# A change to a kernel

A Trainium2 kernel in raw Bass. Each change is traced through the code before it is run; then its result is given, and at the end why.

## The inputs

From the reference program:

~~~python
D_MODEL = 1024
BATCH = 1
SEQ = 1024
DEPTH = 1
BRANCH_WIDTH = D_MODEL // 4
N_BRANCHES = 3
SB_HEADS = 4
SB_HEAD_DIM = BRANCH_WIDTH // SB_HEADS
SB_BLOCK = 128
HGRN_HEADS = 4
HGRN_HEAD_DIM = BRANCH_WIDTH // HGRN_HEADS
HGRN_EXP_CLIP = 60.0
GLA_HEADS = 4
GLA_VALUE_DIM = BRANCH_WIDTH // GLA_HEADS
GLA_KEY_DIM = GLA_VALUE_DIM // 2
GLA_KEY_WIDTH = GLA_HEADS * GLA_KEY_DIM
GLA_GATE_RANK = 16
GLA_TAU = 16.0
CHUNK = 64
NORM_EPS = 1e-5
DEEPNORM_ALPHA = (2 * DEPTH) ** 0.25
DEEPNORM_BETA = (8 * DEPTH) ** -0.25
IN_WIDTHS = (
    BRANCH_WIDTH, BRANCH_WIDTH, BRANCH_WIDTH, BRANCH_WIDTH,
    BRANCH_WIDTH, BRANCH_WIDTH, BRANCH_WIDTH, BRANCH_WIDTH,
    GLA_KEY_WIDTH, GLA_KEY_WIDTH, BRANCH_WIDTH, BRANCH_WIDTH,
    GLA_GATE_RANK,
    D_MODEL, D_MODEL, D_MODEL,
)
IN_SPLITS = tuple(int(s) for s in np.cumsum(IN_WIDTHS)[:-1])
IN_TOTAL = int(sum(IN_WIDTHS))
_first_inputs = first_inputs
_narrow_inputs = first_inputs
HEAD_DIM = 64
RWKV_HEADS = 16
def setup_inputs(seed=0):
    out = dict(first_inputs(seed))
    for name, value in second_inputs(seed + 1).items():
        if name != "x":
            out[name + "_2"] = value
    for name, value in third_inputs(seed + 2).items():
        if name != "x":
            out[name + "_3"] = value
    return out
def setup_inputs(seed=0):
    import zlib
    import numpy as np
    out = dict(_drawn_inputs(seed))
    spreads = {}
    factors = {}
    for name, (base, spread) in spreads.items():
        noise = np.random.default_rng([zlib.crc32(name.encode()), seed]).standard_normal(out[name].shape)
        drawn = base * np.exp(spread * noise) if base else spread * noise
        out[name] = __import__('jax').numpy.asarray(drawn.astype(out[name].dtype))
    for name, factor in factors.items():
        out[name] = (out[name] * factor).astype(out[name].dtype)
    return out
~~~

## The kernel

This version passes the check below. Parts that the changes do not touch are left out, as marked.

~~~python
import numpy as np
from contextlib import ExitStack
import concourse.bass as bass
from concourse import mybir
F32 = mybir.dt.float32
BF16 = mybir.dt.bfloat16
U8 = mybir.dt.uint8
F32R = mybir.dt.float32r
ALU = mybir.AluOpType
ACT = mybir.ActivationFunctionType
AX = mybir.AxisListType
class Queue:
# ... lines 13 to 16 left out
    def wait(self, *tokens):
        for t in tokens:
            if t is None:
                continue
            if isinstance(t, list):
                self.wait(*t)
                continue
            sem, name, value = t
            if self.seen.get(name, 0) < value:
                self.seen[name] = value
                self.eng.wait_ge(sem, value)
    def last(self):
        return (self.sem, self.name, self.n) if self.n else None
    def __call__(self, make, *tokens, sig=True):
        self.wait(*tokens)
        if self.linked:
            self.wait(self.last())
# ... lines 34 to 42 left out
        self.free = []
class Ring:
    def __init__(self, aps):
        self.slots = [Slot(a) for a in aps]
        self.n = 0
    @staticmethod
    def of(slots):
        r = Ring([])
        r.slots = list(slots)
        return r
    def take(self):
        s = self.slots[self.n % len(self.slots)]
        self.n += 1
        f, s.free = s.free, []
        return s, f
class Kern:
    def __init__(self, nc, ctx):
        self.nc, self.ctx = nc, ctx
# ... lines 61 to 65 left out
    def sem(self, name):
        self.nsem += 1
        n = f"{name}_{self.nsem}"
        return self.ctx.enter_context(self.nc.semaphore(n)), n
    def phase(self):
        nc = self.nc
        self.P = Queue(nc.tensor, *self.sem("pe"), False)
        self.V = Queue(nc.vector, *self.sem("dve"), True)
        self.S = Queue(nc.scalar, *self.sem("act"), True)
        self.G = Queue(nc.gpsimd, *self.sem("pool"), True)
        self.D = Queue(nc.sync, *self.sem("sp"), False)
    def fence(self):
# ... lines 78 to 81 left out
        toks = [q.last() for q in qs]
        for q in qs + [self.D]:
            q.wait(*toks)
        self.phase()
    def stored(self, token):
        self.stores[token[1]] = token
    def sb(self, stack, name, shape, dt=F32):
        self.names += 1
        return stack.enter_context(self.nc.sbuf_tensor(f"{name}_{self.names}", shape, dt))
    def dma(self, dst, src, *tokens, q=None, sem=None):
        q = q or self.D
        q.wait(*tokens)
        if sem is None:
            s, n = self.sem("dma")
            sem = [s, n, 0]
        sem[2] += 16
        q.eng.dma_start(dst, src).then_inc(sem[0], 16)
        return (sem[0], sem[1], sem[2])
class Weights:
    def __init__(self, K, stack, units, depth=3, width=1024):
        self.K, self.units, self.depth = K, units, depth
        self.buf = K.sb(stack, "wring", [128, depth, width])
        self.sems = [[*K.sem("w"), 0] for _ in range(depth)]
        self.rel = [None] * depth
        self.issued = 0
        self.n = 0
        self.tok = {}
    def pump(self):
        while self.issued < min(len(self.units), self.n + self.depth):
            i = self.issued
            s = i % self.depth
            self.tok[i] = self.K.dma(self.buf[:, s, 0:self.units[i].shape[-1]], self.units[i], self.rel[s], sem=self.sems[s])
            self.issued += 1
    def get(self):
        self.pump()
        i = self.n
        return self.buf[:, i % self.depth, :].rearrange("p (k c) -> p k c", c=128), self.tok[i]
    def done(self, token):
        self.rel[self.n % self.depth] = token
        self.n += 1
        self.pump()
# ... lines 123 to 130 left out
def split(K, x, high, low, *tokens):
    t = K.S(lambda: K.nc.scalar.activation(high, x, ACT.Copy), *tokens)
    return K.V(lambda: K.nc.vector.tensor_tensor(low, x, high.bitcast(F32), ALU.subtract), t)
def products(K, out, lhs, rhs, start, stop, *tokens, sig=False):
    (a, b), (c, d) = lhs, rhs
    mm = K.nc.tensor.matmul
    K.P(lambda: mm(out, a, c, start=start, stop=False), *tokens, sig=False)
    K.P(lambda: mm(out, b, c, start=False, stop=False), sig=False)
    return K.P(lambda: mm(out, a, d, start=False, stop=stop), sig=sig)
class SplitWeights:
    def __init__(self, K, stack, units, depth=2, width=1024):
        self.K, self.n = K, 0
        self.W = Weights(K, stack, units, depth, width)
        self.parts = K.sb(stack, "wparts", [128, 2, 2, width], F32R)
        self.tok = {}
        self.rel = [None, None]
        self.split(0)
    def split(self, i):
        W = self.W
        if i in self.tok or i >= len(W.units):
            return
        tok = W.get()[1]
        b = i % 2
        self.tok[i] = split(self.K, W.buf[:, i % W.depth, :], self.parts[:, b, 0, :], self.parts[:, b, 1, :],
                            tok, self.rel[b])
        W.done(self.tok[i])
    def get(self):
        i = self.n
        self.split(i)
        self.split(i + 1)
        view = lambda ap: ap.rearrange("p (k c) -> p k c", c=128)
        return (view(self.parts[:, i % 2, 0, :]), view(self.parts[:, i % 2, 1, :])), self.tok[i]
    def done(self, token):
        self.rel[self.n % 2] = token
        self.n += 1
def load_masks(K, stack, A, C):
    lm = K.sb(stack, "lm", [128, 1280], U8)
    with ExitStack() as st:
        wide = K.sb(st, "wide", [128, 1280])
        K.D.wait(K.V(lambda: K.nc.vector.tensor_copy(lm[:, :], wide[:, :]), K.dma(wide[:, :], A["lm"])))
    C.lmask = lm[:, 0:896].rearrange("p (l t) -> p l t", l=7)
    C.lm64 = lm[:, 896:1280].rearrange("p (l t) -> p l t", l=6)
def unit_T(K, W, xT, xtok, pair, free):
    w, tok = W.get()
    for k in range(8):
        for h in range(2):
            t = K.P(lambda: K.nc.tensor.matmul(pair[h], w[:, k, :], xT[:, k, 512 * h:512 * h + 512],
                                               start=(k == 0), stop=(k == 7)),
# ... lines 179 to 185 stand in the diff
    xn = K.sb(stack, "xn", [128, 4, 1024])
    for t in range(8):
        a = S(lambda: nc.scalar.activation(sq[:, :], h[:, t, :], ACT.Square, accum_out=ss[:, t:t + 1]), htok)
    b = V(lambda: nc.vector.tensor_scalar(ss[:, :], ss[:, :], 1.0 / 1024, eps, ALU.mult, ALU.add), a)
    b = S(lambda: nc.scalar.activation(ss[:, :], ss[:, :], ACT.Sqrt), b)
    r = V(lambda: nc.vector.reciprocal(ss[:, :], ss[:, :]), b)
    out = None
    tp = None
    for half in range(2):
        for j in range(4):
            t = 4 * half + j
            nt = V(lambda: nc.vector.tensor_scalar(xn[:, j, :], h[:, t, :], ss[:, t:t + 1], None, ALU.mult),
                   r, tp)
        for k in range(8):
            s, f = banks.take()
# ... lines 201 to 256 stand in the diff
        x = V(lambda: nc.vector.tensor_scalar(stat[:, :, 7], stat[:, :, 7], 1e-6, None, ALU.add))
        x = S(lambda: nc.scalar.activation(stat[:, :, 7], stat[:, :, 7], ACT.Sqrt), x)
        V(lambda: nc.vector.reciprocal(stat[:, :, 7], stat[:, :, 7]), x)
        for t in range(8):
            V(lambda: nc.vector.tensor_scalar(vn[:, t, :], vn[:, t, :], stat[:, t, 6:7], stat[:, t, 7:8],
                                              ALU.subtract, ALU.mult))
            V(lambda: nc.vector.tensor_tensor(vn[:, t, :], vn[:, t, :], lng, ALU.mult), t_g)
            vtok = V(lambda: nc.vector.tensor_tensor(vn[:, t, :], vn[:, t, :], lnb, ALU.add), t_g2)
        ufree = None
        for c in range(4):
            for kind in range(2):
                pair, fr = [], []
                for _ in range(2):
# ... lines 270 to 276 stand in the diff
                    pair[hh].free = [b]
            ug = V(lambda: nc.vector.tensor_tensor(u[:, 0, :], u[:, 0, :], u[:, 1, :], ALU.mult), b)
            for half in range(2):
                s, f = ring.take()
                for j in range(4):
                    t = 4 * half + j
                    a = P(lambda: nc.tensor.matmul(s.ap[:, 128 * j:128 * j + 128], vn[:, t, 128 * c:128 * c + 128],
                                                   ws[:, c, :], start=True, stop=True), vtok, t_ws, f, sig=(j == 3))
                o = mixT[:, c, 512 * half:512 * half + 512]
                bb = bs[:, 128 * c:128 * c + 128].unsqueeze(1).to_broadcast([128, 4, 128])
                b = V(lambda: nc.vector.tensor_tensor(o.rearrange("p (j q) -> p j q", j=4),
                                                      s.ap.rearrange("p (j q) -> p j q", j=4), bb, ALU.add),
# ... lines 289 to 310 stand in the diff
                    t = 2 * q + j
                    a = P(lambda: nc.tensor.matmul(s.ap[:, 256 * j:256 * j + 256], zT[:, 128 * t:128 * t + 128],
                                                   cd[:, :], start=True, stop=True), b, t_cd, f, sig=(j == 1))
                zz = S(lambda: nc.scalar.activation(Z[:, 0, 2 * q:2 * q + 2, :, :],
# ... lines 315 to 321 stand in the diff
            sc = z0[:, 0, :, :]
            V(lambda: nc.vector.tensor_tensor(sc[:, 0], z1[:, 5, 0], z1[:, 5, 1], ALU.add))
            V(lambda: nc.vector.tensor_tensor(sc[:, 1], z1[:, 5, 1], z1[:, 5, 0], ALU.subtract))
            V(lambda: nc.vector.tensor_scalar(z1[:, 5], sc, r2, None, ALU.mult))
            sc = z0[:, 1, :, :]
            V(lambda: nc.vector.tensor_copy(sc[:, 0], z1[:, 6, 1]))
            V(lambda: nc.vector.tensor_scalar(sc[:, 1], z1[:, 6, 0], -1.0, None, ALU.mult))
            V(lambda: nc.vector.tensor_copy(z1[:, 6], sc))
            V(lambda: nc.vector.tensor_tensor(sc[:, 0], z1[:, 7, 1], z1[:, 7, 0], ALU.subtract))
            V(lambda: nc.vector.tensor_tensor(sc[:, 1], z1[:, 7, 1], z1[:, 7, 0], ALU.add))
            V(lambda: nc.vector.tensor_scalar(z1[:, 7, 0], sc[:, 0], r2, None, ALU.mult))
            V(lambda: nc.vector.tensor_scalar(z1[:, 7, 1], sc[:, 1], -r2, None, ALU.mult))
            for hb in (0, 4):
                V(lambda: nc.vector.tensor_tensor(z0[:, hb:hb + 2], z1[:, hb:hb + 2], z1[:, hb + 2:hb + 4], ALU.add))
                V(lambda: nc.vector.tensor_tensor(z0[:, hb + 2:hb + 4], z1[:, hb:hb + 2], z1[:, hb + 2:hb + 4],
                                                  ALU.subtract))
                V(lambda: nc.vector.tensor_copy(z1[:, hb + 3, 0], z0[:, hb + 3, 1]))
                V(lambda: nc.vector.tensor_scalar(z1[:, hb + 3, 1], z0[:, hb + 3, 0], -1.0, None, ALU.mult))
            for hb in (0, 4):
                o = hb // 4
                V(lambda: nc.vector.tensor_tensor(Y[:, o], z0[:, hb], z0[:, hb + 1], ALU.add), yfree)
# ... lines 343 to 349 stand in the diff
                    v = 4 * half + j
                    for m in range(2):
                        a = P(lambda: nc.tensor.matmul(s.ap[:, 128 * j:128 * j + 128], Y[:, v, m, :], dft[:, v, m, :],
# ... lines 353 to 415 stand in the diff
        s, f = ring.take()
        pair.append(s)
        fr += f
    return pair, fr
def rows_steps(K, W, xT, xtok, ring, dst, c, out):
    nc = K.nc
    w, tok = W.get()
    for half in range(2):
        s, f = ring.take()
        for j in range(4):
            t = 4 * half + j
            for k in range(8):
                a = K.P(lambda: nc.tensor.matmul(s.ap[:, 128 * j:128 * j + 128], xT[:, k, 128 * t:128 * t + 128],
                                                 w[:, k, :], start=(k == 0), stop=(k == 7)),
                        tok, xtok, f, sig=(k == 7 and j == 3))
            if j % 2:
                yield
        vt = K.S(lambda: nc.scalar.activation(
            dst[:, 4 * half:4 * half + 4, 128 * c:128 * c + 128],
            s.ap.rearrange("p (j c) -> p j c", j=4), ACT.Copy), a)
        s.free = [vt]
# ... lines 437 to 439 left out
def project(K, W, xT, xtok, ring, out, name, evacuate, rows=128):
    pair, fr = take2(ring)
    w, tok = W.get()
    for k in range(8):
        for h in range(2):
            a = K.P(lambda: K.nc.tensor.matmul(pair[h].ap[0:rows, :], w[:, k, 0:rows],
                                               xT[:, k, 512 * h:512 * h + 512], start=(k == 0), stop=(k == 7)),
                    tok, xtok, fr, sig=(k == 7))
# ... lines 448 to 452 left out
        pair[h].free = [e]
    out[name] = e
    yield
def unit_to(K, W, xT, xtok, ring, out, name, dst, func, scale=1.0):
# ... lines 457 to 459 left out
def stick_breaking(K, C, ring, oring, p, q, k, vn, be, nb, wt, pr, yT, qk, vt, gt):
    nc, P, V, S = K.nc, K.P, K.V, K.S
    avr, tpr = [None, None], [None, None]
    work = [(h, i) for h in range(2) for i in range(8)]
    at = {}
# ... lines 465 to 483 left out
        at[n] = V(lambda: nc.vector.tensor_tensor(be[:, b, 0:L], be[:, b, 0:L], pr[:, b, 1:L + 1], ALU.mult))
# ... lines 485 to 504 left out
        at[n] = evs
# ... lines 506 to 532 left out
def recurrence(K, B, C, ring, nh, dk, q, k, lf, toks, V_n, vcol, vtok, yT, yi, gtok, gain):
    nc, P, V, S = K.nc, K.P, K.V, K.S
    V.wait(P.last(), S.last())
    S.wait(P.last(), V.last())
# ... lines 537 to 541 left out
    ct = V(lambda: nc.vector.tensor_tensor_scan(cum, C.reset, lf, 0.0, ALU.mult, ALU.add), toks)
    a4 = acc[:, 0:nh * 1024].rearrange("p (g j s) -> p g j s", j=4, s=128)
    xr = [None, None]
    for lev in range(-1, 7):
        if lev < 0:
            xt = toks
            left, right = k, q
        else:
            b = lev % 2
            X = Xs[:, b, :]
# ... lines 552 to 562 left out
            left = right = X
# ... lines 564 to 587 left out
    last = c3[:, :, 127:128]
# ... lines 589 to 596 left out
    for half in range(2):
# ... lines 598 to 603 left out
        s.free = [e]
# ... lines 605 to 619 left out
        s.free = [tokS]
# ... lines 621 to 639 left out
        s.free = [e]
# ... lines 641 to 651 left out
        for half in range(2):
# ... lines 653 to 663 left out
def log_sigmoid(K, E, src, stok, bias, dst):
    nc, V, S = K.nc, K.V, K.S
    for h in range(2):
        sl = slice(512 * h, 512 * h + 512)
        e = S(lambda: nc.scalar.activation(E[:, sl], src[h].ap, ACT.Identity, bias=bias), stok, V.last())
        src[h].free = src[h].free + [e]
    S(lambda: nc.scalar.activation(dst, E, ACT.Abs))
    S(lambda: nc.scalar.activation(dst, dst, ACT.Exp, scale=-1.0))
    e = S(lambda: nc.scalar.activation(dst, dst, ACT.Ln, bias=1.0))
    return V(lambda: nc.vector.scalar_tensor_tensor(dst, E, 0.0, dst, ALU.min, ALU.subtract), e)
class Bufs:
    pass
def run(gen):
    for _ in gen:
        pass
def block1(K, C, h, xT, xtok, A, banks):
    nc, P, V, S = K.nc, K.P, K.V, K.S
    ring = Ring(banks)
# ... lines 682 to 687 stand in the diff
        ct = K.dma(cols[:, :], A["c1"])
        hg, cg, cb, lbl = cols[:, 0:2], cols[:, 2:4], cols[:, 4:5], cols[:, 5:7]
        lb, oml, z1 = cols[:, 7:9], cols[:, 9:11], cols[:, 11:13]
        yT = K.sb(st, "yT", [128, 6, 1024])
        T = K.sb(st, "b1t", [128, 10, 1024])
        V(lambda: nc.vector.tensor_tensor(z1, lbl, lbl, ALU.subtract), ct)
        t = V.last()
        t = S(lambda: nc.scalar.activation(z1, z1, ACT.Exp), t)
        V(lambda: nc.vector.reciprocal(lb, z1), t)
        V(lambda: nc.vector.tensor_tensor(z1, z1, lb, ALU.mult))
        V(lambda: nc.vector.tensor_tensor(lb, z1, z1, ALU.subtract))
        lbt = V(lambda: nc.vector.tensor_scalar(oml, lb, -1.0, 1.0, ALU.mult, ALU.add))
        W = Weights(K, st, [A["w1"][i] for i in range(23)] + [A["wg"][i] for i in range(24)], width=1280)
        slots = [h[:, i, :] for i in range(8)] + [T[:, i, :] for i in range(10)]
        cells = lambda ap: ap.rearrange("p (t v) -> p t v", t=8)
        RF, RM = Ring.of(ring.slots[0:3]), Ring.of(ring.slots[3:8])
        def sb_units(p, q, k, v, out):
            yield from unit_to(K, W, xT, xtok, RF, out, "q", q, ACT.Copy, 0.125)
            yield from unit_to(K, W, xT, xtok, RF, out, "k", k, ACT.Copy)
# ... lines 707 to 709 left out
        def hgrn_units(p, q, kk, lf, v, out):
            pair, fr = take2(RF)
            w, tok = W.get()
# ... lines 713 to 719 left out
            for hh in range(2):
                e = S(lambda: nc.scalar.activation(kk[:, 512 * hh:512 * hh + 512], pair[hh].ap, ACT.Sigmoid,
                                                   scale=-1.0), a)
# ... lines 723 to 734 left out
        def gla_units(q, kk, lf, v, out):
# ... lines 736 to 742 left out
            S.wait(V.last())
            yield from project(K, W, xT, xtok, RF, out, "cr", lambda hh, ap, a: S(
                lambda: nc.scalar.activation(cr[:, 512 * hh:512 * hh + 512], ap[0:16, :], ACT.Copy), a), 16)
            pair, fr = take2(RF)
# ... lines 747 to 754 left out
        S.wait(ct)
        with ExitStack() as s3:
            pr = K.sb(s3, "pr", [128, 2, 1025])
            be, nb, wt = h[:, 0:2, :], h[:, 2:4, :], h[:, 4:6, :]
# ... lines 759 to 765 left out
            V.wait(P.last(), S.last())
            S.wait(P.last(), V.last())
# ... lines 768 to 772 left out
        B.sq = B.X.rearrange("p a n -> p (a n)")
# ... lines 774 to 781 left out
        V.wait(P.last(), S.last())
        S.wait(P.last(), V.last())
# ... lines 784 to 786 left out
        V.wait(P.last(), S.last())
        S.wait(P.last(), V.last())
# ... lines 789 to 791 left out
        with ExitStack() as s2:
            merged = K.sb(s2, "merged", [128, 8, 1024])
            sg = K.sb(s2, "sg", [128, 2, 1024])
            sgf = [None, None]
            def merge(br, ring):
                for d in range(8):
                    n = d % 2
                    pair, fr = take2(ring)
                    w, tok = W.get()
                    for k in range(8):
                        for hh in range(2):
                            a = P(lambda: nc.tensor.matmul(pair[hh].ap, w[:, k, :], xT[:, k, 512 * hh:512 * hh + 512],
                                                           start=(k == 0), stop=(k == 7)),
                                  tok, xtok, fr, sig=(k == 7))
# ... lines 806 to 811 left out
                    pair, fr = take2(ring)
# ... lines 813 to 827 left out
            P.wait(V.last())
# ... lines 829 to 831 left out
            wo, rows = T[:, 0:8, :], T[:, 8:10, :]
            ht = K.dma(h[:, :, :], A["x"], *free)
            wt = K.dma(wo, A["wo1"])
            rt = K.dma(rows, A["rows1"])
            P.wait(V.last())
# ... lines 837 to 840 left out
            for t in range(8):
                for hh in range(2):
                    s, f = ring.take()
                    for k in range(8):
                        a = P(lambda: nc.tensor.matmul(s.ap, merged[:, k, 128 * t:128 * t + 128],
                                                       wo[:, k, 512 * hh:512 * hh + 512], start=(k == 0), stop=(k == 7)),
                              mt, wt, f, sig=(k == 7))
# ... lines 848 to 864 left out
    for _ in range(n):
# ... lines 866 to 871 left out
    pair, fr = take2(ring)
    w, tok = W.get()
# ... lines 874 to 881 left out
def rwkv(K, C, W, xT, xtok, A, banks, st, cols, ctok):
    nc, P, V, S, G = K.nc, K.P, K.V, K.S, K.G
    RU, RG, RC, RY = Ring(banks[0:3]), Ring(banks[3:6]), Ring(banks[6:7]), Ring(banks[7:8])
    sb = lambda n, s, d=F32: K.sb(st, n, s, d)
# ... lines 886 to 895 left out
    sg = sb("sg2", [128, 1024])
# ... lines 897 to 900 left out
    D = sb("D", [128, 1024])
# ... lines 902 to 910 left out
    Y2 = sb("Y", [128, 2, 16, 64])
# ... lines 912 to 918 left out
    for q in (S, G, P):
        q.wait(z)
    V(lambda: nc.vector.tensor_scalar(omka, kac, -1.0, 1.0, ALU.mult, ALU.add), ctok)
    wt = K.dma(wup[:, :], A["wup2"])
# ... lines 923 to 939 left out
        pair, fr = take2(RU)
# ... lines 941 to 944 left out
    def evac(pair, a, dst, func, scale=1.0, bias=0.0, *toks):
# ... lines 946 to 967 left out
        vt = shift(*out[-1], muv[:, p:p + 1], vT[:, b, :], pf)
# ... lines 969 to 975 left out
        s.free = [t]
# ... lines 977 to 982 left out
        pair, a = both(wup[0:64, cs], lo[0:64, :], [wt, state["lo"]])
# ... lines 984 to 986 left out
        pair, a = both(wup[64:128, cs], lo[64:128, :], [wt, state["lo"]])
        at = evac(pair, a, av, ACT.Sigmoid, 1.0, a0[:, p:p + 1], state["tmpf"], ctok)
# ... lines 989 to 1014 left out
        pair, a = both(C.bd64, D, [td])
# ... lines 1016 to 1047 left out
        s.free = [e]
# ... lines 1049 to 1051 left out
        pt = state[("prep", p)]
# ... lines 1053 to 1077 left out
        nt = None
# ... lines 1079 to 1140 left out
            state["st"] = V(lambda: nc.vector.scalar_tensor_tensor(ST[:, j, :], w, pc[:, b, cc:cc + 1],
                                                                   zu[:, 2, :], ALU.mult, ALU.add), a, state["y"])
# ... lines 1143 to 1148 left out
        ys_.free = [e]
# ... lines 1150 to 1153 left out
    def finish(p):
        b = p % 2
        gate, fin = gf_[:, 0, :], gf_[:, 1, :]
        Y = Y2[:, b]
        pf1 = state["fin"]
        s16, q16 = ys[:, 0:16], ys[:, 16:32]
        bc = lambda x: x.unsqueeze(2).to_broadcast([128, 16, 64])
        V(lambda: nc.vector.tensor_reduce(s16, Y[:, :, :], AX.X, ALU.add), state["yev"])
        V(lambda: nc.vector.tensor_scalar(s16, s16, 1.0 / 64, None, ALU.mult))
        t = V(lambda: nc.vector.tensor_tensor(Y[:, :, :], Y[:, :, :], bc(s16), ALU.subtract))
        y1 = Y[:, :, :].rearrange("p c v -> p (c v)")
        t = S(lambda: nc.scalar.activation(fin[:, :], y1, ACT.Square), t, pf1)
        V(lambda: nc.vector.tensor_reduce(q16, fin[:, :].rearrange("p (c v) -> p c v", v=64), AX.X, ALU.add), t)
        t = V(lambda: nc.vector.tensor_scalar(q16, q16, 1.0 / 64, 64e-5, ALU.mult, ALU.add))
        t = S(lambda: nc.scalar.activation(q16, q16, ACT.Sqrt), t)
        V(lambda: nc.vector.reciprocal(q16, q16), t)
        yt = V(lambda: nc.vector.tensor_tensor(Y[:, :, :], Y[:, :, :], bc(q16), ALU.mult))
        out = []
        yield from unit_steps(K, W, xT, xtok, RU, out)
        pair, a = out[0]
        gt = evac(pair, a, gate, ACT.Silu, 1.0, 0.0, pf1)
        yield
        for half in range(2):
            s, f = RU.take()
            for c in range(8):
                a = tiles(s.ap[:, 64 * c:64 * c + 64], Y[:, 8 * half + c, :], C.stack, toks=[yt, f], sig=(c == 7))
            state["yfree"][b] = a
            sl = slice(512 * half, 512 * half + 512)
            e = S(lambda: nc.scalar.activation(fin[:, sl], s.ap, ACT.Identity, scale=lnw[:, p:p + 1],
                                               bias=lnb[:, p:p + 1]), a, V.last())
            s.free = [e]
            yield
            V(lambda: nc.vector.tensor_tensor(fin[:, sl], fin[:, sl], bon[:, p % 3, sl], ALU.add), e)
            e = V(lambda: nc.vector.tensor_tensor(fin[:, sl], fin[:, sl], gate[:, sl], ALU.mult), gt)
        d = K.dma(A["mix"][p], fin[:, :], e, sem=fsem[b])
        K.stored(d)
        state["fin"] = [e, d]
    fsem = [[*K.sem("fin"), 0] for _ in range(2)]
    run(prep_lo())
    run(prep(0))
    NP = 8
# ... lines 1195 to 1221 left out
def attention(K, C, W, xs, spare, xtok, A, banks, st):
    nc, P, V, S, G = K.nc, K.P, K.V, K.S, K.G
    RU, RS, RT, RO = Ring(banks[0:2]), Ring(banks[2:4]), Ring(banks[4:6]), Ring(banks[6:8])
    sb = lambda n, s, d=F32: K.sb(st, n, s, d)
# ... lines 1226 to 1265 left out
    def cell(x, pi, c, two=False):
# ... lines 1267 to 1287 left out
    def main(p):
        b = p % 2
        O, ml = O2[:, b], ml2[:, b]
        pt = state[("p", p)]
# ... lines 1292 to 1308 left out
        at = {}
# ... lines 1310 to 1320 left out
        def scores(i):
            pi, gg, h, c0, per, first, last = work[i]
# ... lines 1323 to 1326 left out
            parts = []
# ... lines 1328 to 1341 left out
            for j, (c, prev) in enumerate(parts):
                lo = w * j if (prev or pi == 2) else w * j + 128
                e = S(lambda: nc.scalar.activation(Pm[:, bb, lo:w * j + w], s.ap[:, lo:w * j + w],
                                                   ACT.Exp, bias=ml[:, 0, pi, h, c:c + 1],
                                                   accum_out=ml[:, 1, pi, h, c:c + 1]), t, state["pm"][bb],
# ... lines 1347 to 1349 left out
        def turn(i):
            pi, gg, h, c0, per, first, last = work[i]
            parts, e = at[i]
# ... lines 1353 to 1364 left out
            e = V(lambda: nc.vector.tensor_copy(PT[:, bb, 0:128 * nb], s.ap[:, 0:128 * nb]), a, state["pt"][bb])
            s.free = [e]
            at[i] = [blocks, e]
        def values(i):
            pi, gg, h, c0, per, first, last = work[i]
# ... lines 1370 to 1401 left out
    def tail(p):
# ... lines 1403 to 1405 left out
        done = state[("t", p)]
# ... lines 1407 to 1452 left out
        for x in range(4):
            sl = slice(256 * x, 256 * x + 256)
            V(lambda: nc.vector.reciprocal(den[:, sl], den[:, sl]))
            yield
        e = tt(O[:, 0, :], O[:, 0, :], den, ALU.mult)
        state["O"][b] = K.dma(A["mix"][8 + p], O[:, 0, :], e, sem=fsem)
        K.stored(state["O"][b])
        yield
    run(prep(0))
    for p in range(8):
        side = [tail(p - 1)] if p > 0 else []
        if p < 7:
            side.append(prep(p + 1))
        weave(main(p), *side)
    run(tail(7))
def block2(K, C, h, htok, xT, A, banks):
    nc = K.nc
    with ExitStack() as st:
        ring = Ring(banks)
# ... lines 1472 to 1478 stand in the diff
        K.D.wait(hs)
        for q in (K.P, K.V, K.S, K.G):
            q.wait(hs)
        return xtok
def block2_rest(K, C, hbuf, xT, A, banks):
    nc = K.nc
    with ExitStack() as st:
        with ExitStack() as s2:
            cols = K.sb(s2, "cols2", [128, 112])
            ct = K.dma(cols[:, 0:96], A["c2"])
            load_masks(K, s2, A, C)
            c2 = K.sb(s2, "c2c", [128, 1344])
            t = K.dma(c2[:, :], A["c2c"])
            for q in (K.P, K.V):
                q.wait(t)
            C.mAR, C.stack, C.reset64 = c2[:, 0:128], c2[:, 256:320], c2[:, 320:1344]
            W = Weights(K, s2, [A["w2u"][i] for i in range(33)])
            rwkv(K, C, W, xT, None, A, banks, s2, cols, ct)
            K.fence()
        K.V.wait(*K.stores.values())
        K.D.wait(*K.stores.values())
        with ExitStack() as s2:
            xs = K.sb(s2, "xs", [128, 2, 8, 1024], F32R)
            for k in range(8):
                xtok = split(K, xT[:, k, :], xs[:, 0, k, :], xs[:, 1, k, :])
            W = SplitWeights(K, s2, [A["w2u"][33 + i] for i in range(32)])
            attention(K, C, W, xs, xT, xtok, A, banks, s2)
            K.fence()
        for q in (K.P, K.V, K.S, K.D):
            q.wait(*K.stores.values())
def block2_out(K, C, h, xT, A, banks):
    nc, P, V, S = K.nc, K.P, K.V, K.S
    with ExitStack() as st:
        mix = K.sb(st, "mixs", [128, 2, 16, 1024], F32R)
        M = Weights(K, st, [A["mix"][i] for i in range(16)])
        W = SplitWeights(K, st, [A["wo2"][hh][:, k, :] for hh in range(2) for k in range(16)], 3, 512)
        t1 = K.dma(h[:, :, :], A["hs"])
        slots = Ring(banks).slots
        toks = {}
        for hh in range(2):
            for k in range(16):
                for i in (k, k + 1):
                    if i < 16 and i not in toks:
                        tok = M.get()[1]
# ... lines 1523 to 1525 left out
                for t in range(8):
                    sl = slice(128 * t, 128 * t + 128)
# ... lines 1528 to 1534 left out
                W.done(a)
        K.fence()
    P, V, S = K.P, K.V, K.S
    with ExitStack() as st:
        fw = K.sb(st, "fw", [128, 1024])
        ft = K.dma(fw[:, :], A["fw2"])
        ss = K.sb(st, "ssf", [128, 8])
        sq = K.sb(st, "sqf", [128, 1024])
        for t in range(8):
            a = S(lambda: nc.scalar.activation(sq[:, :], h[:, t, :], ACT.Square, accum_out=ss[:, t:t + 1]), e)
        b = V(lambda: nc.vector.tensor_scalar(ss[:, :], ss[:, :], 1.0 / 1024, 1e-5, ALU.mult, ALU.add), a)
        b = S(lambda: nc.scalar.activation(ss[:, :], ss[:, :], ACT.Sqrt), b)
        V(lambda: nc.vector.reciprocal(ss[:, :], ss[:, :]), b)
        for t in range(8):
            e = V(lambda: nc.vector.scalar_tensor_tensor(h[:, t, :], h[:, t, :], ss[:, t:t + 1], fw[:, :], ALU.mult,
                                                         ALU.mult), ft)
        K.fence()
    return e
class Consts:
# ... lines 1554 to 1565 stand in the diff
        q.wait(*toks)
    return C
def build_program(nc, A):
    with ExitStack() as ctx:
        K = Kern(nc, ctx)
        ps = ctx.enter_context(nc.psum_tensor("ps", [128, 8, 512], F32))
        K.fence_ps = ps[:, 7, :]
        banks = [ps[:, i, :] for i in range(8)]
        C = load_consts(K, ctx, A)
        with ExitStack() as s0:
            xT = K.sb(s0, "xT", [128, 8, 1024])
            t = K.dma(xT[:, :, :], A["xT"])
            with ExitStack() as s1:
                h = K.sb(s1, "h", [128, 8, 1024])
                e = block1(K, C, h, xT, t, A, banks)
                block2(K, C, h, None, xT, A, banks)
# ... lines 1582 to 1589 stand in the diff
def units(blocks):
    w = np.concatenate(blocks, axis=1)
    n = w.shape[1] // 128
    return np.ascontiguousarray(w.reshape(8, 128, n, 128).transpose(2, 1, 0, 3).reshape(n, 128, 1024))
def col(v):
    return np.ascontiguousarray(v.reshape(-1, 128).T)
def zeros(*shape):
    return np.zeros(shape, np.float32)
def consts():
    i=np.arange(128)
    A={}
    cc=np.zeros((128,768),np.float32)
    s=i[:,None]; t=i[None]
    cc[:,0:128]=np.eye(128)
    cc[:,128:256]=(t>=s)
    cc[:,256:384]=(t<s)
    cc[:,384:512]=(s//64==t//64)
    cc[:,512:768]=(s//32==np.arange(256)[None]//64)
# ... lines 1608 to 1617 left out
    mb=np.zeros((128,128+256*2+128),np.float32)
# ... lines 1619 to 1648 left out
def host2(I):
# ... lines 1650 to 1658 left out
    A={}
    A["w2u"]=units(L)
    mu=g("mu_shift")
    A["c2"]=np.ascontiguousarray(np.concatenate([np.zeros((128,8),np.float32)]+[col(g(n)) for n in ("w0","a0","k_k","k_a")]+[col(g("r_k").reshape(-1)),col(g("ln_x_w")),col(g("ln_x_b")),col(mu[:3072]),col(mu[3072:]),np.zeros((128,7),np.float32)],1))
    A["wup2"]=np.ascontiguousarray(np.concatenate([g("w_up"),g("a_up")],0))
    A["nw2"]=col(g("norm_w"))
    A["wo2"]=np.ascontiguousarray(g("w_out").reshape(16,128,2,512).transpose(2,1,0,3))
    A["fw2"]=bc(g("final_norm_w")[None])
    return A
def host3(I):
# ... lines 1669 to 1675 stand in the diff
    A["w3"]=units(cols)
    A["c3"]=np.ascontiguousarray(np.concatenate([I["pre_g_3"][0].reshape(8,128).T, I["b_f_3"][0].T, np.zeros((128,4),np.float32)],1))
    p=np.arange(128)[:,None]; uu=np.arange(128)[None]
    d=np.zeros((128,8,2,128))
    for vv in range(8):
        th=2*np.pi*(((8*uu+vv)*p)%1024)/1024
        d[:,vv,0]=np.cos(th);d[:,vv,1]=np.sin(th)
    A["d3"]=d.reshape(128,2048).astype(np.float32)
    A["rows3"]=np.stack([bc(I["ln_g_3"][0][None]),bc(I["ln_b_3"][0][None]),bc(I["b_s_3"][0].reshape(1,512))])
    A["ws3"]=np.ascontiguousarray(I["w_s_3"][0].transpose(2,0,1).reshape(128,512))
    th=2*np.pi*((p*uu)%128)/128
# ... lines 1687 to 1693 stand in the diff
    import concourse.bacc as bacc
    from concourse.bass_utils import run_bass_kernel_spmd
    I = {k: np.asarray(v) for k, v in inputs.items()}
    A = consts()
    A.update(host1(I))
    A.update(host2(I))
    A.update(host3(I))
    x = I["x"][0]
    A["x"] = np.ascontiguousarray(x.reshape(8, 128, 1024).transpose(1, 0, 2))
    A["xT"] = np.ascontiguousarray(x.T.reshape(8, 128, 1024).transpose(1, 0, 2))
# ... lines 1704 to 1714 left out
~~~

## The check

Each version is built for the chip and then run in the instruction-level simulator with its race detector on. The run must end, and the outputs must be finite and agree with the reference within bounds. A version can fail by a data race, a semaphore race, a deadlock, NaN or inf, wrong values, a read of memory that it has not written, or a refusal by the build. The simulator fills memory that was never written with NaN and refuses most reads of bytes that still belong to an earlier tile. The race detector takes semaphore waits and drains, with what follows from them, as order. Queue order serves between TensorE's matmuls and transposes, except in the row-tile case below; on another engine it does not order a compute instruction's write after an earlier compute instruction's read, whatever the distance. It also counts as data races, when nothing orders them, two engines on one PSUM bank and 32-partition quadrant, reads included; two matmuls from different row tiles of one tiling mode into one bank and quadrant; and two Pool instructions in which different Q7 cores both read or both write the same 16 partitions, the cores being counted from each operand's start partition. A wait on an engine's compute instruction covers its earlier compute instructions. Most reads of SBUF or PSUM bytes last written under another tensor's name are refused, padding included.

## Change 1, to the kernel above

~~~diff
--- before.py
+++ after.py
@@ -179,7 +179,7 @@
                     tok, xtok, free, sig=(k == 7 and h == 1))
     W.done(t)
     return t
-def rms_T(K, stack, h, htok, xT, xfree, gain, eps, ident, banks, off):
+def rms_T(K, stack, h, htok, xT, gain, eps, ident, banks, xs=None):
     nc, V, S, P = K.nc, K.V, K.S, K.P
     sq = K.sb(stack, "sq", [128, 1024])
     ss = K.sb(stack, "ss", [128, 8])
@@ -201,56 +201,82 @@
             for j in range(4):
                 tp = P(lambda: nc.tensor.transpose(s.ap[:, 128 * j:128 * j + 128],
                                                    xn[:, j, 128 * k:128 * k + 128], ident), nt, f, sig=(j == 3))
-            out = S(lambda: nc.scalar.activation(xT[:, k, 512 * half:512 * half + 512], s.ap, ACT.Copy,
-                                                 scale=gain[:, k:k + 1]), tp, xfree)
+            sl = slice(512 * half, 512 * half + 512)
+            if xs is None:
+                out = S(lambda: nc.scalar.activation(xT[:, k, sl], s.ap, ACT.Copy, scale=gain[:, k:k + 1]), tp)
+            else:
+                out = S(lambda: nc.scalar.activation(xs[:, 0, k, sl], s.ap, ACT.Copy, scale=gain[:, k:k + 1]), tp)
+                out = V(lambda: nc.vector.scalar_tensor_tensor(xs[:, 1, k, sl], s.ap, gain[:, k:k + 1],
+                                                               xs[:, 0, k, sl].bitcast(F32), ALU.mult,
+                                                               ALU.subtract), out)
             s.free = [out]
     return out
-def block3(K, C, h, htok, xT, xfree, A, banksets):
+def split_unit(K, W, xs, xtok, pair, free):
+    (wh, wl), tok = W.get()
+    for k in range(8):
+        for h in range(2):
+            sl = slice(512 * h, 512 * h + 512)
+            t = products(K, pair[h], (wh[:, k, :], wl[:, k, :]), (xs[:, 0, k, sl], xs[:, 1, k, sl]),
+                         k == 0, k == 7, tok, xtok, free, sig=(k == 7))
+    W.done(t)
+    return t
+def rows_product(K, slots, left, W, last):
+    n = left.n
+    for k in range(n):
+        parts, ltok = left(k)
+        (wh, wl), tok = W.get()
+        for t in range(8):
+            sl = slice(128 * t, 128 * t + 128)
+            a = products(K, slots[t].ap, (parts[0][:, sl], parts[1][:, sl]),
+                         (wh.rearrange("p k c -> p (k c)"), wl.rearrange("p k c -> p (k c)")),
+                         k == 0, k == n - 1, ltok, tok, slots[t].free, sig=(t == 7 or k == n - 1))
+            if k == n - 1:
+                slots[t].free = last(t, slots[t].ap, a)
+        W.done(a)
+def block3(K, C, h, A, banks):
     nc, P, V, S = K.nc, K.P, K.V, K.S
-    allbanks = banksets
     with ExitStack() as st:
         ident = C.ident
         cols = K.sb(st, "cols", [128, 8 + 4 + 4])
         ct = K.dma(cols[:, :], A["c3"])
         g8 = cols[:, 0:8]
         bf = cols[:, 8:12]
-        ring = Ring(allbanks)
+        ring = Ring(banks)
+        mixT = K.sb(st, "mixT", [128, 8, 1024])
+        stat = K.sb(st, "stat", [128, 8, 8])
+        ss = K.sb(st, "ss3", [128, 8, 2])
+        inner = st.enter_context(ExitStack())
+        xs = K.sb(inner, "xs", [128, 2, 8, 1024], F32R)
         with ExitStack() as s2:
-            xtok = rms_T(K, s2, h, [htok, ct], xT, xfree, g8, 1e-6, ident, ring, 0)
-        mixT = K.sb(st, "mixT", [128, 8, 1024])
-        u = K.sb(st, "ua", [128, 2, 1024])
-        vn = K.sb(st, "vn", [128, 8, 512])
-        W = Weights(K, st, [A["w3"][i] for i in range(20)])
-        stat = K.sb(st, "stat", [128, 8, 8])
-        cmat = K.sb(st, "cmat", [128, 4096])
-        t_c = K.dma(cmat[:, 0:2048], A["d3"][:, 0:2048])
-        dft = cmat[:, 0:2048].rearrange("p (v m u) -> p v m u", v=8, m=2)
-        t_g = K.dma(cmat[:, 2048:2048 + 512], A["lng"][:, :].to_broadcast([128, 512]) if False else A["rows3"][0])
+            xtok = rms_T(K, s2, h, ct, None, g8, 1e-6, ident, ring, xs)
+        K.D.wait(xtok)
+        u = K.sb(inner, "ua", [128, 2, 1024])
+        vn = K.sb(inner, "vn", [128, 8, 512])
+        with ExitStack() as s2:
+            WV = SplitWeights(K, s2, [A["w3v"][k] for k in range(8)], 3, 512)
+            def left(k):
+                return (xs[:, 0, k, :], xs[:, 1, k, :]), xtok
+            left.n = 8
+            rows_product(K, ring.slots, left, WV, lambda t, ap, a: [S(
+                lambda: nc.scalar.activation(vn[:, t, :], ap, ACT.Gelu), a)])
+            vt = S.last()
+            K.D.wait(P.last())
+            S.wait(P.last())
+            V.wait(P.last())
+        cmat = K.sb(inner, "cmat", [128, 4096])
+        t_g = K.dma(cmat[:, 2048:2560], A["rows3"][0])
         t_g2 = K.dma(cmat[:, 2560:3072], A["rows3"][1])
         t_bs = K.dma(cmat[:, 3072:3584], A["rows3"][2])
         t_ws = K.dma(cmat[:, 3584:4096], A["ws3"])
+        W = SplitWeights(K, inner, [A["w3"][i] for i in range(16)])
+        t_c = K.dma(cmat[:, 0:2048], A["d3"][:, 0:2048])
+        dft = cmat[:, 0:2048].rearrange("p (v m u) -> p v m u", v=8, m=2)
         lng, lnb, bs = cmat[:, 2048:2560], cmat[:, 2560:3072], cmat[:, 3072:3584]
         ws = cmat[:, 3584:4096].rearrange("p (h q) -> p h q", h=4)
-        cd = K.sb(st, "cd", [128, 256])
+        cd = K.sb(inner, "cd", [128, 256])
         t_cd = K.dma(cd[:, :], A["cd"])
-        wf = K.sb(st, "wf", [128, 512])
+        wf = K.sb(inner, "wf", [128, 512])
         t_wf = K.dma(wf[:, :], A["wf3"])
-        vt = None
-        for c in range(4):
-            w, tok = W.get()
-            for half in range(2):
-                s, f = ring.take()
-                for j in range(4):
-                    t = 4 * half + j
-                    for k in range(8):
-                        a = P(lambda: nc.tensor.matmul(s.ap[:, 128 * j:128 * j + 128], xT[:, k, 128 * t:128 * t + 128],
-                                                       w[:, k, :], start=(k == 0), stop=(k == 7)),
-                              tok, xtok, f, sig=(k == 7 and j == 3))
-                vt = S(lambda: nc.scalar.activation(
-                    vn[:, 4 * half:4 * half + 4, 128 * c:128 * c + 128],
-                    s.ap.rearrange("p (j c) -> p j c", j=4), ACT.Gelu), a)
-                s.free = [vt]
-            W.done(a)
         for t in range(8):
             V(lambda: nc.vector.bn_stats(stat[:, t, 0:6], vn[:, t, :]), vt)
             x = V(lambda: nc.vector.bn_aggr(stat[:, t, 6:8], stat[:, t, 0:6]))
@@ -270,7 +296,7 @@
                     s, f = ring.take()
                     pair.append(s)
                     fr += f
-                a = unit_T(K, W, xT, xtok, [p.ap for p in pair], fr)
+                a = split_unit(K, W, xs, xtok, [p.ap for p in pair], fr)
                 for hh in range(2):
                     o = u[:, kind, 512 * hh:512 * hh + 512]
                     b = S(lambda: nc.scalar.activation(o, pair[hh].ap, ACT.Gelu if kind == 0 else ACT.Silu), a, ufree)
@@ -289,22 +315,26 @@
                       a, t_bs)
                 s.free = [b]
                 ufree = V(lambda: nc.vector.tensor_tensor(o, o, u[:, 0, 512 * half:512 * half + 512], ALU.mult))
-        zT = K.sb(st, "zT", [128, 1024])
-        Z = K.sb(st, "Z", [128, 2, 8, 2, 128])
-        Y = K.sb(st, "Y", [128, 8, 2, 128])
-        fT = K.sb(st, "fT", [128, 1024])
+        zT = cmat[:, 2048:3072]
+        fT = u[:, 1, :]
+        Z = vn[:, :, :].rearrange("p a (b m c) -> p (a b m c)", b=2, m=2).rearrange("p (z a m c) -> p z a m c",
+                                                                                    z=2, a=8, m=2)
+        Y = K.sb(inner, "Y", [128, 8, 2, 128])
         r2 = float(np.sqrt(0.5))
-        zfree = yfree = ffree = None
-        for c in range(4):
+        at = {"z": [P.last(), V.last()], "y": P.last(), "f": S.last(), "u": ufree}
+        def z_unit():
             pair, fr = [], []
             for _ in range(2):
                 s, f = ring.take()
                 pair.append(s)
                 fr += f
-            a = unit_T(K, W, xT, xtok, [p.ap for p in pair], fr)
+            a = split_unit(K, W, xs, xtok, [p.ap for p in pair], fr)
             for hh in range(2):
-                b = S(lambda: nc.scalar.activation(zT[:, 512 * hh:512 * hh + 512], pair[hh].ap, ACT.Copy), a, zfree)
+                b = S(lambda: nc.scalar.activation(zT[:, 512 * hh:512 * hh + 512], pair[hh].ap, ACT.Copy), a, at["z"])
                 pair[hh].free = [b]
+            return b
+        def transform(b):
+            yfree = at["y"]
             for q in range(4):
                 s, f = ring.take()
                 for j in range(2):
@@ -315,7 +345,7 @@
                                                     s.ap.rearrange("p (a m c) -> p a m c", a=2, m=2), ACT.Copy),
                        a, yfree)
                 s.free = [zz]
-            zfree = a
+            at["z"] = a
             z0, z1 = Z[:, 0, :, :, :], Z[:, 1, :, :, :]
             V(lambda: nc.vector.tensor_tensor(z1[:, 0:4], z0[:, 0:4], z0[:, 4:8], ALU.add), zz)
             V(lambda: nc.vector.tensor_tensor(z1[:, 4:8], z0[:, 0:4], z0[:, 4:8], ALU.subtract))
@@ -343,7 +373,21 @@
                 V(lambda: nc.vector.tensor_tensor(Y[:, o + 4], z0[:, hb], z0[:, hb + 1], ALU.subtract))
                 V(lambda: nc.vector.tensor_tensor(Y[:, o + 2], z0[:, hb + 2], z1[:, hb + 3], ALU.add))
                 yt = V(lambda: nc.vector.tensor_tensor(Y[:, o + 6], z0[:, hb + 2], z1[:, hb + 3], ALU.subtract))
-            fv = fT[:, :].rearrange("p (u v) -> p v u", v=8)
+            return yt
+        def gate_unit():
+            pair, fr = [], []
+            for _ in range(2):
+                s, f = ring.take()
+                pair.append(s)
+                fr += f
+            a = split_unit(K, W, xs, xtok, [p.ap for p in pair], fr)
+            for hh in range(2):
+                sg = S(lambda: nc.scalar.activation(u[:, 0, 512 * hh:512 * hh + 512], pair[hh].ap, ACT.Silu),
+                       a, at["u"])
+                pair[hh].free = [sg]
+            return sg
+        def finish(c, yt, sg):
+            fv = fT.rearrange("p (u v) -> p v u", v=8)
             for half in range(2):
                 s, f = ring.take()
                 for j in range(4):
@@ -353,63 +397,60 @@
                                                        start=(m == 0), stop=(m == 1)), yt, t_c, f,
                               sig=(j == 3 and m == 1))
                 b = V(lambda: nc.vector.tensor_copy(fv[:, 4 * half:4 * half + 4, :],
-                                                    s.ap.rearrange("p (v u) -> p v u", v=4)), a, ffree)
+                                                    s.ap.rearrange("p (v u) -> p v u", v=4)), a, at["f"])
                 s.free = [b]
-            yfree = [a, yt]
-            ft = b
-            pair, fr = [], []
-            for _ in range(2):
-                s, f = ring.take()
-                pair.append(s)
-                fr += f
-            a = unit_T(K, W, xT, xtok, [p.ap for p in pair], fr)
-            for hh in range(2):
-                sg = S(lambda: nc.scalar.activation(u[:, 0, 512 * hh:512 * hh + 512], pair[hh].ap, ACT.Silu),
-                       a, ufree)
-                pair[hh].free = [sg]
+            at["y"] = [a, yt]
             for hh in range(2):
                 s, f = ring.take()
-                ffree = P(lambda: nc.tensor.matmul(s.ap, wf[:, 128 * c:128 * c + 128], fT[:, 512 * hh:512 * hh + 512],
-                                                   start=True, stop=True), ft, t_wf, f)
-                ufree = V(lambda: nc.vector.scalar_tensor_tensor(
+                at["f"] = P(lambda: nc.tensor.matmul(s.ap, wf[:, 128 * c:128 * c + 128],
+                                                     fT[:, 512 * hh:512 * hh + 512], start=True, stop=True),
+                            b, t_wf, f)
+                at["u"] = V(lambda: nc.vector.scalar_tensor_tensor(
                     mixT[:, 4 + c, 512 * hh:512 * hh + 512], s.ap, bf[:, c:c + 1],
-                    u[:, 0, 512 * hh:512 * hh + 512], ALU.add, ALU.mult), ffree, sg)
-                s.free = [ufree]
-        mtok = ufree
-        wo = xT
-        pe_done = P.last()
-        wt = K.dma(xT[:, :, :], A["wo3"], pe_done, V.last(), S.last())
+                    u[:, 0, 512 * hh:512 * hh + 512], ALU.add, ALU.mult), at["f"], sg)
+                s.free = [at["u"]]
+        zt = z_unit()
+        for c in range(4):
+            yt = transform(zt)
+            sg = gate_unit()
+            if c < 3:
+                zt = z_unit()
+            finish(c, yt, sg)
+        inner.close()
+        for q in (S, V, K.D):
+            q.wait(P.last(), V.last(), S.last())
+        slots = ring.slots
+        ms = K.sb(st, "ms", [128, 2, 8, 1024], F32R)
+        y = K.sb(st, "y3", [128, 8, 1024])
+        W = SplitWeights(K, st, [A["wo3"][hh][k] for hh in range(2) for k in range(8)], 3, 512)
         pg = K.sb(st, "pg", [128, 1024])
         pt = K.dma(pg[:, :], A["post3"])
-        ss = K.sb(st, "ss3", [128, 8, 2])
         sq = K.sb(st, "sq3", [128, 512])
-        y = Z[:, 0].rearrange("p a m c -> p (a m c)").rearrange("p (s n) -> p s n", s=2)
-        yfr = [None, None]
-        for t in range(8):
-            two = []
-            for hh in range(2):
-                s, f = ring.take()
-                two.append(s)
-                for k in range(8):
-                    a = P(lambda: nc.tensor.matmul(s.ap, mixT[:, k, 128 * t:128 * t + 128],
-                                                   xT[:, k, 512 * hh:512 * hh + 512], start=(k == 0), stop=(k == 7)),
-                          mtok, wt, f, sig=(k == 7))
-                b = S(lambda: nc.scalar.activation(sq[:, :], s.ap, ACT.Square, accum_out=ss[:, t, hh:hh + 1]), a)
+        mtoks = {}
+        def left(k):
+            for i in (k, k + 1):
+                if i < 8 and i not in mtoks:
+                    mtoks[i] = split(K, mixT[:, i, :], ms[:, 0, i, :], ms[:, 1, i, :])
+            return (ms[:, 0, k, :], ms[:, 1, k, :]), mtoks[k]
+        left.n = 8
+        def first(t, ap, a):
+            yy = y[:, t, 0:512]
+            b = S(lambda: nc.scalar.activation(sq[:, :], ap, ACT.Square, accum_out=ss[:, t, 0:1]), a)
+            return [V(lambda: nc.vector.tensor_tensor(yy, ap, pg[:, 0:512], ALU.mult), b, pt)]
+        def second(t, ap, a):
+            b = S(lambda: nc.scalar.activation(sq[:, :], ap, ACT.Square, accum_out=ss[:, t, 1:2]), a)
             r = ss[:, t, 0:1]
+            c = V(lambda: nc.vector.tensor_tensor(y[:, t, 512:1024], ap, pg[:, 512:1024], ALU.mult), b)
             b = V(lambda: nc.vector.tensor_tensor(r, r, ss[:, t, 1:2], ALU.add), b)
             b = V(lambda: nc.vector.tensor_scalar(r, r, 1.0 / 1024, 1e-6, ALU.mult, ALU.add))
             b = S(lambda: nc.scalar.activation(r, r, ACT.Sqrt), b)
-            b = V(lambda: nc.vector.reciprocal(r, r), b)
-            yy = y[:, t % 2, :]
-            for hh in range(2):
-                b = V(lambda: nc.vector.scalar_tensor_tensor(
-                    yy[:, 512 * hh:512 * hh + 512], two[hh].ap, r, pg[:, 512 * hh:512 * hh + 512],
-                    ALU.mult, ALU.mult), yfr[t % 2], pt)
-                two[hh].free = [b]
-            b = V(lambda: nc.vector.tensor_tensor(yy, yy, h[:, t, :], ALU.add))
-            yfr[t % 2] = K.dma(A["out"][t], yy, b)
-            K.stored(yfr[t % 2])
-    return
+            V(lambda: nc.vector.reciprocal(r, r), b)
+            yy = y[:, t, :]
+            b = V(lambda: nc.vector.scalar_tensor_tensor(yy, yy, r, h[:, t, :], ALU.mult, ALU.add))
+            K.stored(K.dma(A["out"][t], yy, b))
+            return [c]
+        rows_product(K, slots, left, W, first)
+        rows_product(K, slots, left, W, second)
 def take2(ring):
     pair, fr = [], []
     for _ in range(2):
@@ -682,6 +723,9 @@
     with ExitStack() as st:
         cols = K.sb(st, "cols1", [128, 16])
         load_masks(K, st, A, C)
+        tri = K.sb(st, "tri", [128, 640])
+        V.wait(K.dma(tri[:, :], A["cc"][:, 128:768]))
+        C.ge, C.lt, C.bd64, C.bd32 = tri[:, 0:128], tri[:, 128:256], tri[:, 256:384], tri[:, 384:640]
         rst = K.sb(st, "rst", [128, 1024])
         C.reset = rst[:, :]
         V.wait(K.dma(rst[:, :], A["rst"]))
@@ -1472,7 +1516,7 @@
         with ExitStack() as s2:
             nw = K.sb(s2, "nw", [128, 8])
             nt = K.dma(nw[:, :], A["nw2"])
-            xtok = rms_T(K, s2, h, [htok, nt], xT, None, nw, 1e-5, C.ident, ring, 0)
+            xtok = rms_T(K, s2, h, [htok, nt], xT, nw, 1e-5, C.ident, ring)
             hs = K.dma(A["hs"], h[:, :, :], htok)
             K.stored(hs)
             K.fence()
@@ -1554,12 +1598,11 @@
     pass
 def load_consts(K, ctx, A):
     C = Consts()
-    cc = K.sb(ctx, "cc", [128, 768])
+    cc = K.sb(ctx, "cc", [128, 128])
     mb = K.sb(ctx, "mb", [128, 768], BF16)
-    toks = [K.dma(cc[:, :], A["cc"]), K.dma(mb[:, :], A["mb"])]
+    toks = [K.dma(cc[:, :], A["cc"][:, 0:128]), K.dma(mb[:, :], A["mb"])]
     C.tok = toks
-    C.ident, C.ge, C.lt = cc[:, 0:128], cc[:, 128:256], cc[:, 256:384]
-    C.bd64, C.bd32 = cc[:, 384:512], cc[:, 512:768]
+    C.ident = cc[:, :]
     C.identb, C.m2, C.m1, C.m3 = mb[:, 0:128], mb[:, 128:384], mb[:, 384:640], mb[:, 640:768]
     K.fence_sb = cc
     for q in (K.P, K.V, K.S, K.G):
@@ -1582,8 +1625,7 @@
             block2_rest(K, C, None, xT, A, banks)
         h = K.sb(ctx, "h", [128, 8, 1024])
         block2_out(K, C, h, None, A, banks)
-        xT = K.sb(ctx, "xT", [128, 8, 1024])
-        block3(K, C, h, None, xT, None, A, banks)
+        block3(K, C, h, A, banks)
         K.D.wait(*K.stores.values())
 def bc(v):
     return np.ascontiguousarray(np.broadcast_to(v.reshape(1, -1), (128, v.size)))
@@ -1669,7 +1711,7 @@
     w=I["w_in_3"][0]; o=[]
     v=w[:,512:1024]; u=w[:,:512]; g=w[:,1024:1536]; z=w[:,1536:2048]; gb=w[:,2048:]
     c=lambda a,i:a[:,128*i:128*i+128]
-    cols=[c(v,i) for i in range(4)]
+    cols=[]
     for i in range(4): cols+=[c(u,i),c(g,i)]
     for i in range(4): cols+=[c(z,i),c(gb,i)]
     A={}
@@ -1687,7 +1729,8 @@
     s=1/np.sqrt(1024*128)
     A["cd"]=np.concatenate([np.cos(th)*s,-np.sin(th)*s],1).astype(np.float32)
     A["wf3"]=np.ascontiguousarray(I["w_f_3"][0].transpose(1,0,2).reshape(128,512))
-    A["wo3"]=np.ascontiguousarray(I["w_out_3"][0].reshape(8,128,1024).transpose(1,0,2))
+    A["wo3"]=np.ascontiguousarray(I["w_out_3"][0].reshape(8,128,2,512).transpose(2,0,1,3))
+    A["w3v"]=np.ascontiguousarray(v.reshape(8,128,512))
     A["post3"]=bc(I["post_g_3"][0][None])
     return A
 def kernel(**inputs):
~~~

### Trace

1. Hunks in order.
- `rms_T` loses `xfree` and `off`, gains `xs`. With `xs`, S writes the high half and V writes the low half from PSUM.
- `split_unit` and `rows_product` are new: three float32r products per k, the second over eight banks.
- `block3`: `xs`, `u`, `vn`, `cmat`, `cd`, `wf`, `Y` go on an `inner` stack. The v projection uses `w3v` with 512-wide units. `zT`, `fT`, `Z` become views of `cmat`, `u`, `vn`.
- The Fourier loop splits into `z_unit`, `transform`, `gate_unit`, `finish`, with tokens in `at`. The output stage uses `ms`, `y3` and 16 `wo3` units.
- `block1` gains `tri` [128, 640] on its stack `st`; `C.ge`, `C.lt`, `C.bd64`, `C.bd32` point there.
- The `block2` call is adjusted.
- `load_consts`: `cc` shrinks from 768 to 128 columns and keeps only the identity.
- `build_program` drops the second `xT`. Host arrays are relaid.

2. `rms_T` with `xs`. For half 0, k 0, P transposes four blocks into a bank. S writes `xs[:, 0, 0, 0:512]` on `tp`. V then reads the same bank on S's token and writes the low half. S and V are never both in the bank, and `s.free = [out]` is V's token, which follows S's. `nt` waits for `tp` before `xn` is overwritten. V has one PSUM input, `s.ap`. The [P,1] gain and the `xs` high half are in SBUF. Nothing is wrong here.

3. `split_unit`. `w3` has 16 units: i=0..7 as u,g pairs, 8..15 as z,gb pairs. The order taken is z0; then c=0: gb0, z1; c=1: gb1, z2; c=2: gb2, z3; c=3: gb3. That is z,gb,z,gb, matching `cols+=[c(z,i),c(gb,i)]`. Start is on the k=0 first product and stop on the k=7 last product. Each bank holds a single 512-column group, so no `first_mm` clears another group's bits.

4. `rows_product` for v. `w3v` is (8,128,512) and unit k is rows 128k.. of v. For t=0..7 each bank accumulates over k=0..7, one group per bank. At k=7 each t signals and S evacuates with Gelu to `vn[:, t, :]`. The rearrangement with c=128 of a 512-wide part gives k=4 and flattens back to 512. `W.done(a)` releases the parts on the last t's token. This agrees with the indices.

5. Space in `block3` at its widest, in bytes: cc 512, mb 1536, h 32768, cols 64, mixT 32768, stat 256, ss 64, xs 65536, ua 8192, vn 16384, cmat 16384, wring 8192, wparts 16384, cd 1024, wf 2048, Y 8192. The sum is 210304. The Trainium skill's SBUF page gives about 208 KiB usable, so about 2,500 remain. The output stage is smaller: 67968 + 65536 + 32768 + 14336 + 4096 + 2048 = 186752. Both fit.

6. Are the aliases ordered? `zT` covers `lng`/`lnb`, last read by V before the u,g loop; `at["z"]` holds `V.last()`. `Z` covers `vn`, last read by P in the gate matmuls. S writes `Z` waiting on `at["y"] = P.last()`, taken after those matmuls. However, `P.last()` names only signalled instructions, and the last of these is the j=3 matmul, which is issued last. `fT` is `u[:, 1, :]`; its V readers precede on V, and the Queue links V to its own previous instruction. Views keep the names `cmat`, `vn`, `ua`, so no foreign-name read arises.

7. The closing of `inner`: S, V and D wait on P, V and S. P's first new matmul waits on splits from S and V. The weight DMAs go out on D after its wait. Ordered.

8. Output stage. In `second`, V multiplies PSUM after S's Square, and the bank is released on `c`, V's read. Only `rows_product` follows, and every `y` write is on V before the DMA. `sq` is rewritten by linked S. `first` for t=0..7 frees slots on V tokens, which the k=0 matmuls of `second` await.

9. Now the constants. `tri` is allocated in `block1` within `with ExitStack() as st`, directly after `cols1` and `lm`. Its DMA into the bytes of the freed `wide` is issued on D after `K.D.wait(K.V(...tensor_copy...))`, so that reuse is ordered. Only V waits for `tri`; uses by other engines in `block1` are in left-out lines, so no claim is made there.

10. Who reads the four masks after `block1` ends? `rwkv`, called from `block2_rest`, has the printed line `pair, a = both(C.bd64, D, [td])`. Previously `C.bd64` was `cc[:, 384:512]`, on the program-wide `ctx`, and therefore live. Now it is `tri[:, 256:384]`, whose stack closed when `block1` returned.

11. Is `C.bd64` rebound first? `block2_rest` is printed whole: `load_masks` sets `C.lmask` and `C.lm64`, and the next assignment is `C.mAR, C.stack, C.reset64 = c2[...]`. Neither sets `bd64`. `rwkv` receives `cols` and `C`, not `c2`, and no printed line reloads the mask. Some of `rwkv`'s setup is left out, so a rebinding there cannot be seen; the diff adds none.

12. Are the old bytes still intact by then? Address of `tri`: cc 512 + mb 1536 + xT 32768 + h 32768 = 67584, then cols1 64 and lm 1280, giving 68928 to 71488. `bd64` is its columns 256:384, bytes 69952 to 70464. In `block2`, after `block1` closes, `nw` takes 67584 to 67616 and `sq` [128, 1024] from `rms_T` takes 67616 to 71712. S's `activation(sq[:, :], h[:, t, :], ACT.Square, ...)` writes all of `sq`, so every byte of `bd64` is last written under the name `sq`. In `block2_rest`, `h` is gone and the `rwkv` tensors spread across this region, which only adds later owners.

13. The matmul with `C.bd64` as an operand thus reads bytes of a closed tensor last written by another. The check refuses this. Even unrefused, the values would not be a block-diagonal of ones and the head sums would be wrong. An unordered access against the new owners of the bytes is also conceivable, but it depends on their addresses.

14. Weighing: the block 3 rewrite holds up in the printed lines. The moved `bd64` is met earlier, in the first `prep(0)` of `rwkv`, and on every schedule. The forecast is a refused read of another tensor's bytes at `both(C.bd64, D, [td])`, with a data race on the reused bytes as the weaker alternative.

Verdict before the run: it reads memory that it has not written, or goes out of bounds (chance of passing: 7 in 100).

### Result

The version read memory that it had not written, or went out of bounds.

~~~text
RuntimeError: Attempt to read data for sbuf tensor tri_8 (id: 13) accessed memory that's potentially conflicting with
  - sq_21 (line 90, 
~~~

## Trying a fix

Steps 10 and 12 found it: `tri_8` is the closed tensor behind `C.bd64`, and `sq_21` from `rms_T` now owns its bytes. The message is cut after `line 90`. The masks can take storage of `block2_rest`, which spans `rwkv` and `attention` but not `block3`.

~~~diff
--- before.py
+++ after.py
@@ -1528,4 +1528,9 @@
     nc = K.nc
     with ExitStack() as st:
+        tri = K.sb(st, "tri2", [128, 640])
+        tt = K.dma(tri[:, :], A["cc"][:, 128:768])
+        for q in (K.P, K.V, K.S, K.G):
+            q.wait(tt)
+        C.ge, C.lt, C.bd64, C.bd32 = tri[:, 0:128], tri[:, 128:256], tri[:, 256:384], tri[:, 384:640]
         with ExitStack() as s2:
             cols = K.sb(s2, "cols2", [128, 112])
~~~

All four masks are live and loaded before any engine of block 2 reads them. The load follows the fence and the wait on `hs`, so the freed bytes of `h` are safe. Its 2560 bytes equal what `cc` lost, and `cols2` starts at 37376 as before the change; `block3` keeps its saving. The remaining risk is a fault or value error in the rewritten `block3`, which the first failure hid, though its printed waits hold up. Chance of passing: 86 in 100.

The patched version passed the check.

The run confirms that live masks in `block2_rest` remove the refused read and that the rewritten `block3` passes in the simulator; nothing ran on a chip. The patch cures the fault. Of the try's "`sq_21` from `rms_T` now owns its bytes": `sq` closed inside `block2`, so it is an earlier owner. Given up are the change's 2560 bytes during `block2_rest`, and four engines wait for a second load. Which masks besides `C.bd64` need it is not shown.

## Why change 1 failed

The deciding rule comes from the check's text: most reads of SBUF or PSUM bytes last written under another tensor's name are refused.

In the kernel before the change, `cc = K.sb(ctx, "cc", [128, 768])` protected the mask, because `ctx` lives for the whole program.

The message names no reading instruction; `pair, a = both(C.bd64, D, [td])` is the printed reader in `rwkv`, and left-out lines can hold an earlier one. A chip would be harmed too, by the code alone: the matmul would take squares, or still later data, in place of the 64-block mask (not run).

The trace in hindsight. The forecast was right and the cause is the real one. Steps 10 to 12 decided it. Recounting gives the same totals: 210304 and 186752 bytes in `block3`, and 69952 to 70464 for the mask. The patched version leaves both `block3` sums as they are, since `tri2` closes with `block2_rest`.

Step 9 left the other readers of `tri` in `block1` open, and step 11 left open a rebinding in omitted `rwkv` lines; the message shows that a stale `tri` read remained. The patched version rebinds all four masks, so its pass does not tell which of the other three are read after `block1`. Step 13's possible race was a guess; the patch removes that access. Step 14's reading of the block 3 rewrite is borne out by the pass.

To carry over. When a change moves a constant from a program-wide tensor to one on an inner stack, list every later reader of each view held in a shared object such as `C`, and check which tensors take those bytes after the stack closes.
